# A change to a kernel

A Trainium2 kernel in raw Bass. Each change is traced through the code before it is run; then its result is given, and at the end why.

## The inputs

From the reference program:

~~~python
D_MODEL = 1024
BATCH = 1
SEQ = 256
DEPTH = 2
N_META = 16
BLOCK = 128
N_PAD = BLOCK - N_META
FOX_HEADS = 8
FOX_HEAD_DIM = D_MODEL // 16
FOX_WIDTH = FOX_HEADS * FOX_HEAD_DIM
GLA_HEADS = 4
GLA_WIDTH = D_MODEL // 2
GLA_DV = GLA_WIDTH // GLA_HEADS
GLA_DK = GLA_DV // 2
GLA_KWIDTH = GLA_HEADS * GLA_DK
GLA_GATE_RANK = 16
GLA_GATE_TEMP = 16.0
D_FF = ((8 * D_MODEL // 3 + 127) // 128) * 128
RMS_EPS = 1e-6
SPLIT_SIZES = (FOX_WIDTH, FOX_WIDTH, FOX_WIDTH, FOX_HEADS, GLA_KWIDTH, GLA_KWIDTH, GLA_WIDTH, GLA_GATE_RANK, GLA_WIDTH, D_MODEL, D_MODEL)
N_IN = 3 * FOX_WIDTH + FOX_HEADS + 2 * GLA_KWIDTH + 2 * GLA_WIDTH + GLA_GATE_RANK + 2 * D_MODEL
N_A_LAYERS = DEPTH // 2
N_B_LAYERS = DEPTH - N_A_LAYERS
MEM_TOKENS = 256
D_FF_2 = 2816
HEAD_DIM = 64
MEM_HEADS = 4
MEM_WIDTH = MEM_HEADS * HEAD_DIM
MLSTM_HEADS = 4
MLSTM_HEAD_DIM = 192
MLSTM_WIDTH = MLSTM_HEADS * MLSTM_HEAD_DIM
MLSTM_CHUNK = 128
CONV_WIDTH = 4
HEADS_PER_GROUP = 4
NUM_BUCKETS = 32
def setup_inputs(seed=0):
    out = dict(first_inputs(seed))
    for name, value in second_inputs(seed + 1).items():
        if name != "x":
            out[name + "_2"] = value
    return out
def setup_inputs(seed=0):
    import zlib
    import numpy as np
    out = dict(_drawn_inputs(seed))
    spreads = {}
    factors = {'g_gla_out': 2.799,
     'g_pre_ffn2': 3.656,
     'g_post_ffn2': 5.236,
     'ffn1_norm_2': 8.0,
     'ffn2_norm_2': 8.0,
     'mix_norm_2': 7.617,
     'mem_norm_2': 8.0,
     'mem_q_norm_2': 8.0,
     'mem_k_norm_2': 8.0,
     'a_h_norm_2': 41.966,
     'b_q_norm_2': 42.457,
     'kv_norm_2': 33.094,
     'kv_k_norm_2': 37.492,
     'rel_bias_2': 50.829}
    for name, (base, spread) in spreads.items():
        noise = np.random.default_rng([zlib.crc32(name.encode()), seed]).standard_normal(out[name].shape)
        drawn = base * np.exp(spread * noise) if base else spread * noise
        out[name] = __import__('jax').numpy.asarray(drawn.astype(out[name].dtype))
    for name, factor in factors.items():
        out[name] = (out[name] * factor).astype(out[name].dtype)
    return out
~~~

## The kernel

This version passes the check below. Parts that the changes do not touch are left out, as marked.

~~~python
import math
from contextlib import ExitStack
import numpy as np
import concourse.bass as bass
from concourse import mybir
F32 = mybir.dt.float32
F32R = mybir.dt.float32r
ALU = mybir.AluOpType
ACT = mybir.ActivationFunctionType
AX_X = mybir.AxisListType.X
P = 128
D = 1024
KD = D // P
SEQ = 256
N_META = 16
T1 = N_META + SEQ
# ... lines 17 to 20 left out
NEG = -1e30
RING = 7
# ... lines 23 to 28 stand in the diff
FOX_W = FOX_HEADS * HD
GLA_HEADS, GLA_DK, GLA_DV = 4, 64, 128
# ... lines 31 to 39 left out
DIL_HEADS = 4
# ... lines 41 to 108 left out
B_HEAD = [("bq", 0, s) for s in (0, 2, 4, 1)]
B_ORDER = [("bq", 0, 3), ("bq", 0, 5), ("mkv", 1, 0), ("bq", 0, 6), ("mkv", 1, 1), ("bq", 0, 7), ("mkv", 1, 2), ("mkv", 1, 3)]
B_NORMS = (B_HEAD + B_ORDER)[0:10]
B_GROUPS = [(0, (0, 1, 2)), (12, (3, 4, 5)), (None, (6,)), (24, (7,)), (None, (8,)), (28, (9,))]
B_GROUP_AT, B_GROUP_STEP = (2, 4, 5, 6, 7, 8), (1, 4, 5, 6, 7, 8)
B_UNIT_STEP, B_MEM_STEP, B_TURN_STEP = 3, 10, 10
B_IDLE, B_EARLY = 4, 4
B_ROW_AT = (4, 6, 8)
B_BANK = (0, 2, 3, 6, 1, 4, 5, 7)
# ... lines 118 to 149 left out
    for L in range(DEPTH):
# ... lines 151 to 192 left out
        self.first, self.banks = 0, 2
def weave(main, sides, count):
    count.step = 0
    for _ in main:
        count.step += 1
        for g in sides:
            next(g, None)
    for g in sides:
        for _ in g:
            for o in sides:
                if o is not g:
                    next(o, None)
# ... lines 205 to 217 left out
def program(nc, IN, out):
    ctx = ExitStack()
    sems = {}
    def S(name):
        if name not in sems:
            sems[name] = ctx.enter_context(nc.semaphore(name))
        return sems[name]
    E, A, V, G, Y = nc.tensor, nc.scalar, nc.vector, nc.gpsimd, nc.sync
    plan = weights(IN)
    UNITS = len(plan)
    AT = {key: u for u, (key, *_) in enumerate(plan)}
# ... lines 229 to 246 left out
    stat_a, stat_b, cols_a = fixed.take("stat_a", 8), fixed.take("stat_b", 8), fixed.take("cols_a", 8)
# ... lines 248 to 278 left out
    T = SEQ
# ... lines 280 to 282 left out
    k_sh = keep.take("k_sh", 6, T)
# ... lines 284 to 318 left out
    b_q = mb.take("b_q", 8, T)
    hd = mb.pair("hd", 6, T)
    b_km = mb.take("b_km", 2, T)
    b_vm = mb.take("b_vm", 2, 256)
    SSb = [mb.take(f"ssb{i}", 3 * T) for i in range(2)]
    PPb = [mb.take(f"ppb{i}", 3 * T) for i in range(3)]
    masks = CONST_AT["causal"][0]
    PTb = [mb.take(f"ptb{i}", 3 * T) for i in range(2)] + [cst[:, masks:masks + 3 * T]]
    dgb = [mb.take(f"dgb{i}", P) for i in range(2)]
# ... lines 328 to 341 left out
    bank = [ctx.enter_context(nc.psum_tensor(f"bank{i}", [P, 512], F32)) for i in range(8)]
    def C(name):
        a, w = CONST_AT[name]
        return cst[:, a:a + w]
# ... lines 346 to 357 left out
    def slab(t, u):
        _, _, rows, a, w = plan[u]
        return t[0:rows, u % RING, 0:a * w].rearrange("p (a b) -> p a b", a=a)
    def flat(t, u):
        _, _, rows, a, w = plan[u]
# ... lines 363 to 371 left out
        L, g = (i, 3) if kind == "m" else (i // 2, 1 + 4 * (i % 2))
# ... lines 373 to 396 left out
    MEM_UNITS = [(pair, i, t0, n, 2 * pair + hh, hh) for pair in range(2) for i, (t0, n) in enumerate(TOK_TILES2) for hh in range(2)]
    MEM_N = len(MEM_UNITS)
    B_UNITS_N = 2 * DIL_HEADS
# ... lines 400 to 402 left out
    def query_scale(at, pair, tile, hh):
        c0 = at + 4 * pair + 2 * tile + hh
        return rq[:, c0:c0 + 1]
# ... lines 406 to 414 stand in the diff
        pair, i, hh = n // 4, n // 2 % 2, n % 2
        return pair, i, hh, TOK_TILES2[i][0], TOK_TILES2[i][0] + P
    def mem_pair(m):
        return m // 2, m % 2, TOK_TILES2[m % 2][0]
    def b_raw(n):
        name, _, s = B_NORMS[n]
        return b_q[:, s, :] if name == "bq" else b_km[:, s, :]
    def sync_program():
# ... lines 423 to 427 left out
        for u, (key, pieces, rows, a, w) in enumerate(plan):
# ... lines 429 to 431 left out
            if u >= RING:
                Y.wait_ge(S("used"), u - RING + 1)
# ... lines 434 to 441 left out
    def gpsimd_program():
# ... lines 443 to 466 left out
        for L in range(DEPTH):
            u = AT["d", 2 * L, NF - 1]
            G.wait_ge(S("used"), u + 1)
# ... lines 470 to 479 left out
            ones = C("ones")[0:1, :].unsqueeze(1).broadcast_to([1, FOX_HEADS // 2, T1])
            for odd, r in ((0, 64), (1, 0)):
                for dst, row in ((qa, r + 1), (ka, r)):
                    G.dma_start(dst[row:row + 1, odd::2, :], ones).then_inc(S("aug"), 16)
# ... lines 484 to 489 left out
        G.wait_ge(S("used"), u + 1)
        G.dma_start(ms, IN["mem_2"][0].rearrange("(t p) d -> p t d", p=P)).then_inc(S("mem_in"), 16)
        u = AT["d", 4, NF - 1]
        G.wait_ge(S("used"), u + 1)
# ... lines 494 to 500 left out
        G.wait_ge(S("used"), u + 1)
# ... lines 502 to 509 left out
    def tensor_program():
# ... lines 511 to 518 stand in the diff
            E.wait_ge(lo_ready[u % RING], u // RING + 1)
            for k in K:
                mm(out_, w(k, 1), x(k, 0), False, False)
            for k in K:
                m = mm(out_, w(k, 0), x(k, 1), False, last and k == K[-1])
            return m
        def xin(cols):
            return lambda k, part: (xh, xl)[part][:, k, cols[0]:cols[1]]
        def slab_cols(u, c0, w):
            return lambda k, part: slab((whi, wlo)[part], u)[:, k, c0:c0 + w]
        def stat(cols, b, after=None):
# ... lines 530 to 544 left out
        def head(slabs, x, fill, stat_at=None):
            n = x(0, 0).shape[1]
            def low(k):
                E.wait_ge(S("xlo"), KD * fill + k + 1)
                for b, M, u in slabs:
                    m = mm(bank[b][0:M, 0:n], slab(whi, u)[:, k, 0:M], x(k, 1), False, k == KD - 1)
                    if k == KD - 1:
                        m.then_inc(S("used"), 1)
# ... lines 553 to 573 left out
        def next_bank():
            i = c.proj - c.first
            if c.banks == MIX_FIRST:
                before = [j for j in range(i) if MIX_BANKS[j] == MIX_BANKS[i]]
                if before:
                    E.wait_ge(S("evac"), c.first + before[-1] + 1)
# ... lines 580 to 585 left out
        def project(key, x, M=P):
# ... lines 587 to 589 left out
            products(bank[b][0:M, 0:n], u, slab_cols(u, 0, M), x).then_inc(S("used"), 1)
# ... lines 591 to 633 left out
        def ffn(F):
# ... lines 635 to 645 left out
            for j in range(J, NF):
# ... lines 647 to 673 left out
                if F == 7 and j in RES_AT:
# ... lines 675 to 679 left out
                    for k in range(4):
                        t0, d0 = N_META + q // 2 * P, 4 * (q % 2)
# ... lines 682 to 756 left out
        def mixer1(L):
            x, xq = xin(cols1), xin(out_cols1[L])
            q0, q1 = out_cols1[L]
            def main():
# ... lines 761 to 781 left out
            def gla():
# ... lines 783 to 834 left out
                for h in H:
# ... lines 836 to 849 left out
                    mm(bank[4][:, 0:T1], C("mean128"), (xa, ybuf[:, 5:7, :])[h % 2][:, 1, :], True, True).then_inc(S("go_ms"), 1)
                    yield
            tv0 = c.tv
            def fox():
# ... lines 854 to 857 left out
                for i in range(FOX_N + 3):
                    if i < FOX_N:
                        pair, tl, t0, n, h, hh, W = units[i]
# ... lines 861 to 863 left out
                        mm(bank[2][:, 0:W], qa[:, h, t0:t0 + P], ka[:, h, 0:W], True, True).then_inc(S("fox_s"), 1)
                    if 0 <= i - 2 < FOX_N:
                        pair, tl, t0, n, h, hh, W = units[i - 2]
# ... lines 867 to 875 left out
                    if 0 <= i - 3 < FOX_N:
                        pair, tl, t0, n, h, hh, W = units[i - 3]
# ... lines 878 to 883 left out
                        for st, (s0, ns) in enumerate(key_tiles(W)):
                            m = mm(bank[6][:, t0:t0 + n], fox_v(pair, st)[:, HD * hh:HD * hh + P],
                                   ybuf_pt[(i - 3) % 2][:, st * P:st * P + n], hh == 0 and st == 0, hh == 1 and s0 + ns == W)
                        m.then_inc(S("fox_pv"), 1)
                    yield
            weave(main(), [gla(), fox()], c)
            for s in range(4):
                for name in MIX_OUT[L]:
                    u, o = AT[name, L, s], ofp if name == "fo" else ogp
                    for q in range(2):
# ... lines 894 to 896 left out
                        elif s == q == 0 and name == "fo":
                            E.wait_ge(S("fox_o"), 4 * L + 4)
# ... lines 899 to 908 stand in the diff
                E.wait_ge(S("m_free"), KD * L + 6 + d % 2 + 1)
                products(bank[d][:, 0:out_cols[1] - out_cols[0]], u, slab_cols(u, 0, P), xin(out_cols)).then_inc(S("used"), 1)
        def mixer2a():
            x = xin(cols2)
            xm = lambda k, part: a_mp[part][:, k, :]
            tv0, hn0, out0 = c.tv, c.hn, c.out
            taken = lambda key: c.first + A_TAKEN[key] + 1
            def main():
# ... lines 917 to 928 left out
                for n, k in enumerate(A_CELL_ROWS):
# ... lines 930 to 945 left out
                    for d, u in enumerate(us):
                        m = mm(bank[A_BANK[d]][:, 0:T], slab(whi, u)[:, k, :], cellp[1][:, k, :], False, n == KD - 1)
                        if n == KD - 1:
                            m.then_inc(S("used"), 1)
                    yield
            def turns():
                for n, key in enumerate(A_VALUES):
                    while c.step < A_STEP[key] + 1:
                        yield
                    E.wait_ge(S("evac"), taken(key))
                    if c.tv > 0:
                        E.wait_ge(S("tv_c"), c.tv)
                    turn_values([vz[:, 0, :], vz[:, 1, :]], n % 2, TOK_TILES2, 6)
                    yield
            def norms():
                for n, key in enumerate(A_NORMS):
                    while c.step < A_STEP[key] + 2:
                        yield
                    E.wait_ge(S("hn_sq"), hn0 + n + 1)
                    if n > 1:
                        E.wait_ge(S("hn_rs"), hn0 + n - 1)
                    if c.mub > 0:
                        E.wait_ge(S("a_w"), 2 * c.mub)
                    if key[0] == "aq":
                        for tile in range(2):
                            m = mm(bank[A_NORM_BANK[n]][:, 2 * tile:2 * tile + 2], hsq[:, n % 2, tile * P:tile * P + P], C("mean64")[:, HALVES], True, True)
                    else:
                        m = mm(bank[A_NORM_BANK[n]][:, 0:T], C("mean64"), hsq[:, n % 2, :], True, True)
                        c.out += 1
                    m.then_inc(S("hn_ms"), 1)
                    c.hn += 1
                    yield
# ... lines 978 to 1029 left out
            def memory():
                for m, step in enumerate(A_MEM_AT):
                    pair, tl, t0 = mem_pair(m)
# ... lines 1033 to 1039 left out
                    for hh in range(2):
                        mm(bank[2][:, hh * T:hh * T + T], a_qm[:, pair, t0:t0 + P], a_km[:, 2 * pair + hh, :], True, True).then_inc(S("mem_s"), 1)
# ... lines 1042 to 1052 left out
                    if tl == 0:
                        E.wait_ge(S("tv_c"), tv0 + 1 + A_VALUES.index(("mkv", 2 + pair)))
# ... lines 1055 to 1062 left out
            xo = lambda k, part: cellp[part][:, k, :]
            for d in range(A_EARLY, KD):
                u = AT["awo", 0, d]
                products(bank[A_BANK[d]][:, 0:T], u, slab_cols(u, 0, P), xo).then_inc(S("used"), 1)
        def shared_kv():
# ... lines 1068 to 1070 left out
            def main():
                head_projects(keys[0:HEAD], x, FILL["kv"])
                yield
                for key in keys[HEAD:]:
                    project(key, x)
                    yield
                yield
            def norms():
                while c.step < 2:
                    yield
                for i in range(6):
                    E.wait_ge(S("hn_sq"), c.hn + 1)
                    E.wait_ge(S("hn_rs"), c.hn - 1)
                    mm(bank[6 + i % 2][:, 0:T], C("mean64"), ksq[:, i, :], True, True).then_inc(S("hn_ms"), 1)
                    c.hn += 1
                    c.out += 1
                    yield
            def turns():
                for i, step in enumerate(KV_TURN):
                    while c.step < step:
                        yield
                    E.wait_ge(S("evac"), c.first + KV_ORDER.index(6 + i) + 1)
                    if c.tv > 0:
                        E.wait_ge(S("tv_c"), c.tv)
                    turn_values(kzb, i % 2, TOK_TILES2, 5)
                    yield
            weave(main(), [norms(), turns()], c)
        def mixer2b():
            x = xin(cols2)
            xm = lambda k, part: b_mp[part][:, k, :]
            xo = lambda k, part: hd[part][:, k, :] if k < 6 else b_hm[part][:, k - 6, :]
            hn0, tv0, out0 = c.hn, c.tv, c.out
            def main():
                head_projects(B_HEAD, x, FILL["b"])
                yield
                for i, key in enumerate(B_ORDER, HEAD):
                    if key[0] == "mkv":
                        E.wait_ge(S("mp_lo"), 2 * KD)
                    if i >= HEAD + 2:
                        E.wait_ge(S("evac"), c.proj - 1)
# ... lines 1111 to 1122 stand in the diff
            def norms():
                for q, (at, members) in enumerate(B_GROUPS):
                    while c.step < B_GROUP_AT[q]:
                        yield
                    E.wait_ge(S("hn_sq"), hn0 + members[-1] + 1)
                    if q == 0:
                        E.wait_ge(S("evac"), c.first + 1)
                    else:
                        E.wait_ge(S("hn_rs"), hn0 + q)
                    if at is None:
                        m = mm(bank[7][:, 0:T], C("mean64"), bsq[:, members[0] % 6, :], True, True)
                    else:
                        for j, n in enumerate(members):
                            for tile in range(2):
                                m = mm(bank[7][:, 4 * j + 2 * tile:4 * j + 2 * tile + 2], bsq[:, n % 6, tile * P:tile * P + P], C("mean64")[:, HALVES], True, True)
                    m.then_inc(S("hn_ms"), 1)
            def turns():
                for s in range(2):
                    while c.step < B_TURN_STEP + s:
                        yield
                    E.wait_ge(S("evac"), c.first + 10 + s + 1)
                    E.wait_ge(S("hn_rs"), hn0 + len(B_GROUPS))
                    E.wait_ge(S("tv_c"), c.tv)
                    turn_values([b_vz[:, 0, :], b_vz[:, 1, :]], s, TOK_TILES2, 7)
            def scores(b):
                pair, i, groups = B_BATCHES[b]
                t0 = TOK_TILES2[i][0]
                W = t0 + P
                E.wait_ge(S("evac"), c.first + (3, 6)[pair])
# ... lines 1152 to 1160 stand in the diff
                for n in range(B_UNITS_N + 3):
                    while c.step < B_UNIT_STEP + n:
# ... lines 1163 to 1168 stand in the diff
                        E.wait_ge(S("b_c"), n - 2)
                        if pair == 1 and i == 0:
                            E.wait_ge(S("b_out"), 3)
                        for g in range(3):
                            for k in range(ns):
                                for hh in range(2):
                                    v = (4 * g + 2 * pair + hh) * HD
                                    m = mm(b_outs(g)[half_rows(hh), t0:t0 + P], v_sh[:, k, v:v + HD],
# ... lines 1177 to 1191 stand in the diff
                        yield
                    m, odd = i // 2, i % 2
                    if not odd and m < MEM_PAIRS:
# ... lines 1195 to 1201 stand in the diff
                            R = half_rows(hh)
# ... lines 1203 to 1211 stand in the diff
                                ins = mm(bank[1][:, hh * T + st * P:hh * T + st * P + P], b_pp[(m - 1) % 2][:, hh, st * P:st * P + P], dgm[hh], True, True)
                        ins.then_inc(S("mem_t"), 1)
                    if odd and m > 0:
                        pair, tl, t0 = mem_pair(m - 1)
# ... lines 1216 to 1218 left out
                        elif tl == 0:
                            E.wait_ge(S("mem_o"), 2 + pair)
                        for st in range(2):
                            for hh in range(2):
                                v = (2 * pair + hh) * HD
                                ins = mm(bank[7][half_rows(hh), t0:t0 + P], b_vm[:, st, v:v + HD], b_pt[(m - 1) % 2][:, hh, st * P:st * P + P], st == 0, st == 1)
                                if st == 1:
                                    ins.then_inc(S("mem_pv"), 1)
            weave(main(), [norms(), turns(), dilated(), memory()], c)
            E.wait_ge(S("mem_o"), 4)
# ... lines 1229 to 1235 stand in the diff
        E.wait_ge(S("par0"), 16)
        E.transpose(bank[0][0:P, 0:16], g1[0:16, :], ident[0:16, 0:16]).then_inc(S("gain_t"), 1)
        turn_rows()
        E.wait_ge(S("gains"), 1)
        for L in range(DEPTH):
# ... lines 1241 to 1253 left out
    def scalar_program():
# ... lines 1255 to 1265 left out
        def hi_until(n):
            while c.hi < min(n, UNITS):
                u = c.hi
                A.wait_ge(full[u % RING], full_at[u])
                if u >= RING:
                    A.wait_ge(S("used"), u - RING + 1)
                A.activation(flat(whi, u), flat(wraw, u), ACT.Copy).then_inc(S("hi"), 1)
# ... lines 1273 to 1275 left out
        def squares(src, n, ready, part=range(KD)):
# ... lines 1277 to 1297 left out
        def in_squares(name, cols, part=range(KD)):
            squares(lambda k: hT[:, k, cols[0]:cols[1]], cols[1] - cols[0], lambda k: wait_h(A, H_OF_FILL[name], k), part)
        def fill_high(name, cols, k):
            wait_h(A, H_OF_FILL[name], k)
            dst = b_mp[0][:, k, :] if name == "kv" else xh[:, k, cols[0]:cols[1]]
            A.activation(dst, hT[:, k, cols[0]:cols[1]], ACT.Copy, scale=fill_gain(name)(k)).then_inc(S("xhi"), 1)
# ... lines 1304 to 1406 left out
        def mixer1(L):
            q0, q1 = out_cols1[L]
            def main():
# ... lines 1410 to 1567 left out
        def mixer2a():
# ... lines 1569 to 1587 left out
            def main():
# ... lines 1589 to 1616 left out
            def turns():
                for key in A_VALUES:
                    while c.step < A_STEP[key] + 1:
                        yield
                    name, s = key
                    if name == "av":
                        turned([a_v[:, i, s * P:s * P + P] for i in range(2)], TOK_TILES2, 6)
                    else:
                        turned([a_vm[:, 3 * HD * (2 * i + s - 2):3 * HD * (2 * i + s - 2) + 4 * HD].rearrange("p (b c) -> p b c", c=P)[:, :, 0:HD]
                                for i in range(2)], TOK_TILES2, 6, True)
                    yield
            def norms():
                for n, key in enumerate(A_NORMS):
                    while c.step < A_STEP[key] + 2:
                        yield
                    A.wait_ge(S("hn_ms"), hn0 + n + 1)
                    if key[0] == "aq":
                        rsqrt(rq[:, 24 + 4 * key[1]:28 + 4 * key[1]], bank[A_NORM_BANK[n]][:, 0:4], "hn_rsq")
                    else:
                        rsqrt(hsq[:, n % 2, :], bank[A_NORM_BANK[n]][:, 0:T], "hn_rsq")
                    c.hn += 1
                    yield
# ... lines 1639 to 1646 left out
            def silus():
                for h in range(ML_HEADS):
# ... lines 1649 to 1653 left out
                    R = slice(r0, r0 + n)
# ... lines 1655 to 1690 left out
            def memory():
                for m, step in enumerate(A_MEM_AT):
                    pair, tl, t0 = mem_pair(m)
# ... lines 1694 to 1719 left out
        def shared_kv():
            def square(s):
                A.wait_ge(S("evac"), c.first + KV_ORDER.index(s) + 1)
                A.activation(ksq[:, s, :], kraw[:, s, :], ACT.Square).then_inc(S("hn_sq"), 1)
            def main():
                c.first = c.proj
                in_squares("kv", cols2)
                hi_until(AT["kv", 0, 0] + HEAD + 1)
                stat(cols2, 7)
                for s in range(HEAD):
                    square(s)
                yield
                for i, s in enumerate(KV_ORDER[HEAD:]):
                    ahead(("kv", 0, s))
                    if s < 6:
                        square(s)
                    fill_high("f6", cols2, i)
                    yield
                yield
            def norms():
                while c.step < 2:
                    yield
                for i in range(6):
                    A.wait_ge(S("hn_ms"), c.hn + 1)
                    rsqrt(ksq[:, i, :], bank[6 + i % 2][:, 0:T], "hn_rsq")
                    c.hn += 1
                    yield
            def turns():
                for s, step in enumerate(KV_TURN):
                    while c.step < step:
                        yield
                    turned([v_sh[:, i, s * P:s * P + P] for i in range(2)], TOK_TILES2, 5)
                    yield
# ... lines 1753 to 1756 left out
        def mixer2b():
            hn0 = c.hn
            def square(n):
                A.wait_ge(S("evac"), c.first + n + 1)
                A.activation(bsq[:, n % 6, :], b_raw(n), ACT.Square).then_inc(S("hn_sq"), 1)
            def main():
# ... lines 1763 to 1781 left out
            def norms():
                for q, (at, members) in enumerate(B_GROUPS):
                    while c.step < B_GROUP_STEP[q]:
                        yield
                    A.wait_ge(S("hn_ms"), hn0 + q + 1)
                    if at is None:
                        rsqrt(bsq[:, members[0] % 6, :], bank[7][:, 0:T], "hn_rsq")
                    else:
                        rsqrt(rq[:, at:at + 4 * len(members)], bank[7][:, 0:4 * len(members)], "hn_rsq")
            def turns():
                for s in range(2):
# ... lines 1793 to 1799 stand in the diff
                    for e in B_SCALES[n]:
                        z = e % 2
                        A.wait_ge(S("b_r"), e + 1)
# ... lines 1803 to 1808 stand in the diff
                        if n >= 5:
                            A.wait_ge(S("b_pv"), n - 3 - n % 2)
                        ins = A.activation(pt[:, 0:min(cut, 4 * P)], bank[2][:, 0:min(cut, 4 * P)], ACT.Copy)
# ... lines 1812 to 1818 stand in the diff
                        if e >= 3:
                            A.wait_ge(S("b_t"), e - 2)
# ... lines 1821 to 1834 stand in the diff
                        yield
                    m, odd = i // 2, i % 2
                    stats = (stat_b, cols_a)
                    if odd and m < MEM_PAIRS:
# ... lines 1839 to 1841 left out
                        for hh in range(2):
                            ins = A.activation(dgm[hh], ident, ACT.Copy, scale=stats[m % 2][:, 6 + hh:7 + hh])
                        ins.then_inc(S("mem_d"), 1)
                    if not odd and m > 0:
# ... lines 1846 to 1848 left out
                        A.activation(b_pt[(m - 1) % 2], bank[1].rearrange("p (a t) -> p a t", a=2), ACT.Copy).then_inc(S("mem_c"), 1)
                    if not odd and m < MEM_PAIRS:
                        A.wait_ge(S("mem_nm"), MEM_PAIRS + m + 1)
                        if m == 0:
                            A.wait_ge(S("used"), AT["mkv", 1, 3] + 1)
                        elif m >= 2:
                            A.wait_ge(S("mem_t"), MEM_PAIRS + m - 1)
                        exp_ln()
                        for hh in range(2):
                            pair, tl, t0 = mem_pair(m)
                            A.activation(b_pp[m % 2][:, hh, :], bank[4 + hh][:, 0:T], ACT.Exp, bias=stats[m % 2][:, 2 + hh:3 + hh], scale=query_scale(24, pair, tl, hh),
                                         accum_out=stats[m % 2][:, 4 + hh:5 + hh]).then_inc(S("mem_e"), 1)
                    if odd and m > 0:
                        pair, tl, t0 = mem_pair(m - 1)
                        if tl == 1:
                            A.wait_ge(S("mem_pv"), MEM_N + 2 * m)
                            A.activation(b_hm[0][:, pair, :], bank[7][:, 0:T], ACT.Copy).then_inc(S("mem_oh"), 1)
            def squares_of():
                for i in range(HEAD, len(B_NORMS)):
# ... lines 1868 to 1874 stand in the diff
                if d > 0:
                    fill_high("f7", cols2, d - 1)
# ... lines 1877 to 1888 left out
        for L in range(DEPTH):
# ... lines 1890 to 1899 left out
    def vector_program():
# ... lines 1901 to 1968 left out
        def to_lo(dst, src, hi, ready, n):
            V.wait_ge(S(ready), n)
            return V.tensor_tensor(dst, src, hi.bitcast(F32), ALU.subtract)
# ... lines 1972 to 2088 left out
                        V.tensor_tensor(zb[i % 2][:, 0:w], b[:, 0:w], scaled, ALU.mult).then_inc(S("evac"), 1)
                    else:
                        V.tensor_copy(zb[i % 2][:, 0:w], b[:, 0:w]).then_inc(S("evac"), 1)
# ... lines 2092 to 2108 left out
                V.tensor_tensor(rst2[0:GATE_RANK, :], b[0:GATE_RANK, 0:T1], rst[0:GATE_RANK, :], ALU.mult).then_inc(S("evac"), 1)
                b = took(("gq", L, 0))
                V.scalar_tensor_tensor(gq[:, 0, :], b[:, 0:T1], GLA_DK ** -0.5, rst, ALU.mult, ALU.mult).then_inc(S("evac"), 1)
                b = took(("gq", L, 1))
                V.scalar_tensor_tensor(gq[:, 1, :], b[:, 0:T1], GLA_DK ** -0.5, rst, ALU.mult, ALU.mult).then_inc(S("evac"), 1)
                for q in range(2):
                    b = took(("gk", L, q))
                    V.tensor_tensor(gk[:, q, :], b[:, 0:T1], rst, ALU.mult).then_inc(S("evac"), 1)
# ... lines 2117 to 2127 left out
                    V.scalar_tensor_tensor(dst[64:128, 2 * s + 1, a0:a1], b[64:128, 0:a1 - a0], scale, rst[64:128, a0:a1], ALU.mult, ALU.mult).then_inc(S("evac"), 1)
# ... lines 2129 to 2141 left out
                        own(V.tensor_tensor_scan(cum, C("ones")[H8, :], cum, 0.0, ALU.mult, ALU.add))
# ... lines 2143 to 2148 left out
                            own(V.tensor_tensor_scan(z, C("ones"), z, 0.0, ALU.mult, ALU.add))
# ... lines 2150 to 2155 left out
                    V.tensor_tensor(gr[:, i, q0:q1], b[:, 0:q1 - q0], rst[:, q0:q1], ALU.mult).then_inc(S("evac"), 1)
# ... lines 2157 to 2162 left out
                    V.tensor_tensor(smh[:, i, q0:q1], b[:, 0:q1 - q0], rst[:, q0:q1], ALU.mult).then_inc(S("evac"), 1)
# ... lines 2164 to 2329 left out
        def mixer2a():
# ... lines 2331 to 2370 left out
                V.tensor_tensor(cf, b[32:36, 0:T], rst[H4, N_META:T1], ALU.mult).then_inc(S("evac"), 1)
# ... lines 2372 to 2412 left out
                own(V.tensor_tensor_scan(cf, C("ones")[H4, 0:T], cf, 0.0, ALU.mult, ALU.add))
# ... lines 2414 to 2417 left out
                own(V.tensor_tensor_scan(mu, C("ones")[H4, 0:T], ci, 0.0, ALU.mult, ALU.max))
# ... lines 2419 to 2439 left out
            def norms():
                for n, key in enumerate(A_NORMS):
# ... lines 2442 to 2448 left out
                    else:
                        rsqrt(hsq[:, n % 2, :], bank[A_NORM_BANK[n]][:, 0:T], "hn_rs")
                        V.wait_ge(S("hn_rs"), hn0 + n + 1)
                        for hh in range(2):
                            R = slice(64 * hh, 64 * hh + 64)
# ... lines 2454 to 2458 left out
            def cells():
                for h in range(ML_HEADS):
# ... lines 2461 to 2489 left out
                    for q, (i, r0, n) in enumerate(A_PIECES[h]):
                        R = slice(r0, r0 + n)
                        ins = V.scalar_tensor_tensor(cell[i][R], bank[3][R, q * T:q * T + T], gain3[R, i:i + 1], tmp[R, 1, :], ALU.mult, ALU.mult)
                    ins.then_inc(S("a_cn"), 1)
            def memory():
                for m, step in enumerate(A_MEM_AT):
                    pair, tl, t0 = mem_pair(m)
# ... lines 2497 to 2529 left out
        def shared_kv():
# ... lines 2531 to 2533 left out
                V.tensor_tensor(kraw[:, s, :], b[:, 0:T], rs, ALU.mult).then_inc(S("evac"), 1)
            def main():
# ... lines 2536 to 2550 left out
                        V.tensor_tensor(kzb[s % 2], b[:, 0:T], rs, ALU.mult).then_inc(S("evac"), 1)
# ... lines 2552 to 2554 left out
            def norms():
                while c.step < 3:
                    yield
                for i in range(6):
                    V.wait_ge(S("hn_rsq"), c.hn + 1)
                    V.wait_ge(S("evac"), c.first + KV_ORDER.index(i) + 1)
                    rsqrt(ksq[:, i, :], bank[6 + i % 2][:, 0:T], "hn_rs")
                    V.wait_ge(S("hn_rs"), c.hn + 1)
                    V.scalar_tensor_tensor(k_sh[:, i, :], kraw[:, i, :], gain2[:, 77:78], ksq[:, i, :], ALU.mult, ALU.mult).then_inc(S("hn_out"), 1)
                    c.hn += 1
                    yield
# ... lines 2566 to 2569 left out
        def mixer2b():
            hn0 = c.hn
            rs = rst[:, N_META:T1]
            def take(i):
                name, _, s = key = (B_HEAD + B_ORDER)[i]
                V.wait_ge(S("used"), AT[key] + 1)
# ... lines 2576 to 2585 left out
            def main():
# ... lines 2587 to 2605 left out
            def norms():
                for q, (at, members) in enumerate(B_GROUPS):
                    while c.step < B_GROUP_STEP[q]:
                        yield
                    V.wait_ge(S("hn_rsq"), hn0 + q + 1)
                    if at is None:
                        n = members[0]
                        rsqrt(bsq[:, n % 6, :], bank[7][:, 0:T], "hn_rs")
                        V.wait_ge(S("hn_rs"), hn0 + q + 1)
                        V.wait_ge(S("evac"), c.first + n + 1)
                        V.scalar_tensor_tensor(b_raw(n), b_raw(n), gain2[:, 75:76], bsq[:, n % 6, :], ALU.mult, ALU.mult).then_inc(S("hn_out"), 1)
                    else:
                        rsqrt(rq[:, at:at + 4 * len(members)], bank[7][:, 0:4 * len(members)], "hn_rs")
                        V.wait_ge(S("hn_rs"), hn0 + q + 1)
            def add_bias(b):
                pair, i, groups = B_BATCHES[b]
                W = TOK_TILES2[i][0] + P
                if b == 0:
                    V.wait_ge(S("bias_in"), 16 * 12)
                V.wait_ge(S("b_s"), 2 * b + 2)
                V.wait_ge(S("hn_rs"), hn0 + pair + 1)
# ... lines 2627 to 2633 stand in the diff
            def greatest(hh, W, added):
                mx, nm = (stat_a[:, 4 * hh + y:4 * hh + y + 1] for y in range(2))
                V.wait_ge(S("b_sb"), added)
# ... lines 2637 to 2668 stand in the diff
                        yield
                    m, odd = i // 2, i % 2
                    stats = (stat_b, cols_a)[m % 2]
                    if odd and m < MEM_PAIRS:
                        V.wait_ge(S("mem_e"), MEM_N + 2 * m + 2)
                        V.reciprocal(stats[:, 6:8], stats[:, 4:6]).then_inc(S("mem_r"), 1)
# ... lines 2675 to 2682 left out
                        V.scalar_tensor_tensor(stats[:, 2:4], stats[:, 0:2], -1.0, rq[:, c0:c0 + 2], ALU.mult, ALU.mult).then_inc(S("mem_nm"), 1)
                    if odd and m > 0:
# ... lines 2685 to 2691 stand in the diff
                    lo_until(AT["g", 7, 0] + HEAD)
                add_out(d, ("bo", 0, d), "f7", B_BANK)
# ... lines 2694 to 2707 left out
        for L in range(DEPTH):
# ... lines 2709 to 2744 left out
~~~

## The check

Each version is built for the chip and then run in the instruction-level simulator with its race detector on. The run must end, and the outputs must be finite and agree with the reference within bounds. A version can fail by a data race, a semaphore race, a deadlock, NaN or inf, wrong values, a read of memory that it has not written, or a refusal by the build. The simulator fills memory that was never written with NaN and refuses most reads of bytes that still belong to an earlier tile. The race detector takes semaphore waits and drains, with what follows from them, as order. Queue order serves between TensorE's matmuls and transposes, except in the row-tile case below; on another engine it does not order a compute instruction's write after an earlier compute instruction's read, whatever the distance. It also counts as data races, when nothing orders them, two engines on one PSUM bank and 32-partition quadrant, reads included; two matmuls from different row tiles of one tiling mode into one bank and quadrant; and two Pool instructions in which different Q7 cores both read or both write the same 16 partitions, the cores being counted from each operand's start partition. A wait on an engine's compute instruction covers its earlier compute instructions. Most reads of SBUF or PSUM bytes last written under another tensor's name are refused, padding included.

## Change 1, to the kernel above

~~~diff
--- before.py
+++ after.py
@@ -23,6 +23,7 @@
 SLOT = 1024
 LEAD = 4
 AWAKE = 8
+MIX_AWAKE = (0, 6)
 HEAD = 4
 TAIL = 3
 FOX_HEADS, HD = 8, 64
@@ -406,9 +407,12 @@
     HALVES = slice(63, 65)
     def half_rows(hh):
         return slice(64 * hh, 64 * hh + 64)
-    B_BATCHES = [(0, 0, range(3)), (0, 1, range(2)), (0, 1, range(2, 3)), (1, 0, range(3)), (1, 1, range(2)), (1, 1, range(2, 3))]
-    B_BATCH_STEP = (0, 2, 3, 4, 6, 7)
-    B_SCALES = [(), (0,), (1,), (), (2, 3), (4,), (5,), (), (6, 7), (), ()]
+    B_BATCHES = [(0, 0, range(3)), (0, 1, range(2)), (0, 1, range(2, 3)), (1, 0, range(3)), (1, 1, range(3))]
+    B_BATCH_STEP = (0, 2, 3, 4, 6)
+    B_SCALES = [(), (0,), (1,), (), (2, 3), (4,), (5,), (6,), (7,), (), ()]
+    B_PAIR_DONE = (6, 10)
+    def b_score(hh, j, W):
+        return bank[hh][:, j * W:j * W + W] if j * W < 512 else bank[HEAD + hh][:, 0:W]
     def b_outs(g):
         return (bank[3][:, 0:T], bank[3][:, T:2 * T], bank[6][:, T:2 * T])[g]
     def b_unit(n):
@@ -511,8 +515,7 @@
         c = Count()
         def mm(out_, lhsT, rhs, first, last):
             return E.matmul(out_, lhsT, rhs, start=first, stop=last, skip_group_check=True)
-        def products(out_, u, w, x, n_k=KD, first=True, last=True, k0=0):
-            K = range(k0, k0 + n_k)
+        def products(out_, u, w, x, K=range(KD), first=True, last=True):
             E.wait_ge(S("hi"), u + 1)
             for k in K:
                 mm(out_, w(k, 0), x(k, 0), first and k == K[0], False)
@@ -899,10 +902,12 @@
                         elif s == q == 0:
                             E.wait_ge(S("evac"), c.proj)
                             E.wait_ge(S("go_out"), 4 * L + 4)
-                        m = products(bank[b][:, 0:q1 - q0], u, slab_cols(u, q * P, P), lambda k, part: o[part][:, k, q0:q1], n_k=4)
+                        m = products(bank[b][:, 0:q1 - q0], u, slab_cols(u, q * P, P), lambda k, part: o[part][:, k, q0:q1], range(4))
                         m.then_inc(S("used") if q == 1 else S("m_half"), 1)
             out_cols = out_cols1[L]
             E.wait_ge(S("m_free"), KD * L + 6)
+            for _ in range(MIX_AWAKE[L]):
+                mm(bank[0][:, 0:SEQ], C("mean1024"), C("ones")[:, 0:SEQ], True, True)
             head([(d, P, AT["wo", L, d]) for d in range(HEAD)], xin(out_cols), FILL[f"y{L}"])
             for d in range(HEAD, KD):
                 u = AT["wo", L, d]
@@ -1111,12 +1116,17 @@
                     c.proj += 1
                     products(b_bank(i)[:, 0:T], AT[key], slab_cols(AT[key], 0, P), xm if key[0] == "mkv" else x).then_inc(S("used"), 1)
                     yield
-                for _ in range(B_IDLE):
+                for z in range(B_IDLE):
+                    if z == B_IDLE - 1:
+                        E.wait_ge(S("b_sb"), 2 * len(B_BATCHES))
+                        E.wait_ge(S("b_out"), 3)
+                        u = AT["bo", 0, 0]
+                        products(bank[B_BANK[0]][:, 0:T], u, slab_cols(u, 0, P), xo, (0, 2, 4), last=False)
                     yield
                 E.wait_ge(S("b_out"), 6)
                 for d in range(B_EARLY):
                     u = AT["bo", 0, d]
-                    products(bank[B_BANK[d]][:, 0:T], u, slab_cols(u, 0, P), xo, n_k=6, last=False)
+                    products(bank[B_BANK[d]][:, 0:T], u, slab_cols(u, 0, P), xo, (1, 3, 5) if d == 0 else range(6), first=d > 0, last=False)
                     yield
                 yield
                 yield
@@ -1152,9 +1162,11 @@
                 if b > 0:
                     E.wait_ge(S("b_sb"), 2 * b)
                 for j, g in enumerate(groups):
+                    if j * W >= 512:
+                        E.wait_ge(S("evac"), c.first + 12)
                     for hh in range(2):
                         R = half_rows(hh)
-                        m = mm(bank[hh][:, j * W:j * W + W], b_q[R, 2 * g + pair, t0:t0 + P], k_sh[R, 2 * g + pair, 0:W], True, True)
+                        m = mm(b_score(hh, j, W), b_q[R, 2 * g + pair, t0:t0 + P], k_sh[R, 2 * g + pair, 0:W], True, True)
                         if g == groups[-1]:
                             m.then_inc(S("b_s"), 1)
             def dilated():
@@ -1163,6 +1175,15 @@
                         yield
                     if n in B_BATCH_STEP:
                         scores(B_BATCH_STEP.index(n))
+                    if 0 <= n - 2 < B_UNITS_N:
+                        i = b_unit(n - 2)[1]
+                        E.wait_ge(S("b_d"), n - 1)
+                        if n - 2 > 0:
+                            E.wait_ge(S("b_c"), n - 2)
+                        for q in range(3 * (i + 1)):
+                            o = bank[2][:, q * P:q * P + P] if q < 4 else bank[6][:, (q - 4) * P:(q - 3) * P]
+                            m = mm(o, PPb[(n - 2) % 3][:, q * P:q * P + P], dgb[(n - 2) % 2], True, True)
+                        m.then_inc(S("b_t"), 1)
                     if 0 <= n - 3 < B_UNITS_N and n % 2 == 0:
                         pair, i, _, t0, W = b_unit(n - 3)
                         ns = i + 1
@@ -1177,15 +1198,6 @@
                                            PTb[(n - 4 + hh) % 3][:, (g * ns + k) * P:(g * ns + k) * P + P], k == 0, k == ns - 1)
                                     if g == 2 and k == ns - 1:
                                         m.then_inc(S("b_pv"), 1)
-                    if 0 <= n - 2 < B_UNITS_N:
-                        i = b_unit(n - 2)[1]
-                        E.wait_ge(S("b_d"), n - 1)
-                        if n - 2 > 0:
-                            E.wait_ge(S("b_c"), n - 2)
-                        for q in range(3 * (i + 1)):
-                            o = bank[2][:, q * P:q * P + P] if q < 4 else bank[6][:, (q - 4) * P:(q - 3) * P]
-                            m = mm(o, PPb[(n - 2) % 3][:, q * P:q * P + P], dgb[(n - 2) % 2], True, True)
-                        m.then_inc(S("b_t"), 1)
             def memory():
                 for i in range(2 * MEM_PAIRS + 2):
                     while c.step < B_MEM_STEP + i:
@@ -1195,7 +1207,7 @@
                         pair, tl, t0 = mem_pair(m)
                         E.wait_ge(S("hn_out"), out0 + 1 + pair)
                         if m == 0:
-                            E.wait_ge(S("evac"), c.first + 12)
+                            E.wait_ge(S("b_sb"), 2 * len(B_BATCHES))
                         else:
                             E.wait_ge(S("mem_e"), MEM_N + 2 * m)
                         for hh in range(2):
@@ -1203,9 +1215,7 @@
                             mm(bank[4 + hh][:, 0:T], b_q[R, 6 + pair, t0:t0 + P], b_km[R, pair, :], True, True).then_inc(S("mem_s"), 1)
                     if not odd and m > 0:
                         E.wait_ge(S("mem_d"), m)
-                        if m == 1:
-                            E.wait_ge(S("b_sb"), 2 * len(B_BATCHES))
-                        else:
+                        if m > 1:
                             E.wait_ge(S("mem_c"), MEM_PAIRS + m - 1)
                         for hh in range(2):
                             for st in range(2):
@@ -1229,7 +1239,7 @@
             for d in range(KD):
                 u = AT["bo", 0, d]
                 if d < B_EARLY:
-                    products(bank[B_BANK[d]][:, 0:T], u, slab_cols(u, 0, P), xo, n_k=2, first=False, k0=6).then_inc(S("used"), 1)
+                    products(bank[B_BANK[d]][:, 0:T], u, slab_cols(u, 0, P), xo, (6, 7), first=False).then_inc(S("used"), 1)
                 else:
                     products(bank[B_BANK[d]][:, 0:T], u, slab_cols(u, 0, P), xo).then_inc(S("used"), 1)
         E.wait_ge(S("in"), 64)
@@ -1793,7 +1803,7 @@
                     while c.step < B_TURN_STEP + s:
                         yield
                     turned([b_vm[:, i, s * P:s * P + P] for i in range(2)], TOK_TILES2, 7)
-            def dilated():
+            def scales():
                 for n in range(B_UNITS_N + 3):
                     while c.step < B_UNIT_STEP + n:
                         yield
@@ -1803,6 +1813,14 @@
                         if e >= 2:
                             A.wait_ge(S("b_t"), e - 1)
                         A.activation(dgb[z], C("flip"), ACT.Copy, scale=stat_a[:, 4 * z + 3:4 * z + 4]).then_inc(S("b_d"), 1)
+            def output(pair, g):
+                if g == 1:
+                    A.wait_ge(S("b_out"), 3 * pair + 1)
+                A.activation(hd[0][:, 2 * g + pair, :], b_outs(g), ACT.Copy).then_inc(S("b_oh"), 1)
+            def dilated():
+                for n in range(B_UNITS_N + 3):
+                    while c.step < B_UNIT_STEP + n:
+                        yield
                     if 0 <= n - 2 < B_UNITS_N:
                         pt, cut = PTb[(n - 2) % 3], 3 * P * (b_unit(n - 2)[1] + 1)
                         A.wait_ge(S("b_t"), n - 1)
@@ -1812,7 +1830,11 @@
                         if cut > 4 * P:
                             ins = A.activation(pt[:, 4 * P:cut], bank[6][:, 0:cut - 4 * P], ACT.Copy)
                         ins.then_inc(S("b_c"), 1)
-                    exps = () if n >= B_UNITS_N or n % 4 == 2 else (n - 1, n) if n % 4 == 3 else (n,)
+                    if n in B_PAIR_DONE:
+                        A.wait_ge(S("b_pv"), n - 2)
+                        for g in (0, 2):
+                            output(B_PAIR_DONE.index(n), g)
+                    exps = () if n >= B_UNITS_N or n == 2 else (2, 3) if n == 3 else (n,)
                     for e in exps:
                         z, W = e % 2, b_unit(e)[4]
                         A.wait_ge(S("b_nm"), e + 1)
@@ -1821,14 +1843,8 @@
                         exp_ln()
                         A.activation(PPb[e % 3][:, 0:3 * W], SSb[z][:, 0:3 * W], ACT.Exp, bias=stat_a[:, 4 * z + 1:4 * z + 2],
                                      accum_out=stat_a[:, 4 * z + 2:4 * z + 3]).then_inc(S("b_e"), 1)
-                    if 0 <= n - 3 < B_UNITS_N:
-                        pair, i, hh = b_unit(n - 3)[0:3]
-                        if i == 1 and hh == 1:
-                            A.wait_ge(S("b_pv"), n - 2)
-                            for g in (0, 2, 1):
-                                if g == 1:
-                                    A.wait_ge(S("b_out"), 3 * pair + 1)
-                                A.activation(hd[0][:, 2 * g + pair, :], b_outs(g), ACT.Copy).then_inc(S("b_oh"), 1)
+                    if n in B_PAIR_DONE:
+                        output(B_PAIR_DONE.index(n), 1)
             def memory():
                 for i in range(2 * MEM_PAIRS + 2):
                     while c.step < B_MEM_STEP + i:
@@ -1868,7 +1884,7 @@
                     while c.step < i - 2:
                         yield
                     square(i)
-            weave(main(), [norms(), squares_of(), turns(), dilated(), memory()], c)
+            weave(main(), [scales(), squares_of(), norms(), turns(), dilated(), memory()], c)
             c.proj += 12
             for d in range(KD):
                 ahead(("bo", 0, d))
@@ -2627,7 +2643,7 @@
                 for hh in range(2):
                     h = 2 * pair + hh
                     for j, g in enumerate(groups):
-                        ins = V.scalar_tensor_tensor(SSb[hh][:, g * W:g * W + W], bank[hh][:, j * W:j * W + W], query_scale(12 * pair, g, i, hh),
+                        ins = V.scalar_tensor_tensor(SSb[hh][:, g * W:g * W + W], b_score(hh, j, W), query_scale(12 * pair, g, i, hh),
                                                      bias[:, 4 * g + h, T - W:T], ALU.mult, ALU.add)
                     ins.then_inc(S("b_sb"), 1)
                     yield hh
@@ -2637,32 +2653,45 @@
                 own(V.reduce_max(mx, SSb[hh][:, 0:3 * W], AX_X))
                 wait_own()
                 V.tensor_scalar(nm, mx, -1.0, None, ALU.mult).then_inc(S("b_nm"), 1)
+            def scales():
+                for n in range(B_UNITS_N + 3):
+                    while c.step < B_UNIT_STEP + n:
+                        yield
+                    for e in B_SCALES[n]:
+                        z = e % 2
+                        V.wait_ge(S("b_e"), e + 1)
+                        V.reciprocal(stat_a[:, 4 * z + 3:4 * z + 4], stat_a[:, 4 * z + 2:4 * z + 3]).then_inc(S("b_r"), 1)
+            def output(pair, j, g):
+                s = 2 * g + pair
+                to_lo(hd[1][:, s, :], b_outs(g), hd[0][:, s, :], "b_oh", 3 * pair + j + 1).then_inc(S("b_out"), 1)
             def dilated():
                 adding = None
                 for n in range(B_UNITS_N + 3):
                     while c.step < B_UNIT_STEP + n:
                         yield
-                    for e in B_SCALES[n]:
-                        z = e % 2
-                        V.wait_ge(S("b_e"), e + 1)
-                        V.reciprocal(stat_a[:, 4 * z + 3:4 * z + 4], stat_a[:, 4 * z + 2:4 * z + 3]).then_inc(S("b_r"), 1)
                     if n in B_BATCH_STEP:
                         b = B_BATCH_STEP.index(n)
                         adding = add_bias(b)
                         if n % 4 == 0:
                             greatest(next(adding), P, 2 * b + 1)
+                        elif n < HEAD:
+                            for hh in adding:
+                                if n == 3:
+                                    greatest(hh, T, 2 * b + hh + 1)
                         else:
-                            for hh in adding:
-                                if n % 4 == 3:
-                                    greatest(hh, T, 2 * b + hh + 1)
+                            greatest(next(adding), T, 2 * b + 1)
+                            next(adding)
+                    elif n == B_UNITS_N - 1:
+                        greatest(1, T, 2 * b + 2)
+                        output(0, 2, 1)
                     elif n < B_UNITS_N:
                         greatest(next(adding), P, 2 * b + 2)
-                    if 0 <= n - 3 < B_UNITS_N:
-                        pair, i, hh = b_unit(n - 3)[0:3]
-                        if i == 1 and hh == 1:
-                            for j, g in enumerate((0, 2, 1)):
-                                s = 2 * g + pair
-                                to_lo(hd[1][:, s, :], b_outs(g), hd[0][:, s, :], "b_oh", 3 * pair + j + 1).then_inc(S("b_out"), 1)
+                    if n in B_PAIR_DONE:
+                        pair = B_PAIR_DONE.index(n)
+                        for j, g in enumerate((0, 2)):
+                            output(pair, j, g)
+                        if pair == 1:
+                            output(1, 2, 1)
             def memory():
                 for i in range(2 * MEM_PAIRS + 2):
                     while c.step < B_MEM_STEP + i:
@@ -2685,7 +2714,7 @@
                         pair, tl, t0 = mem_pair(m - 1)
                         if tl == 1:
                             to_lo(b_hm[1][:, pair, :], bank[7][:, 0:T], b_hm[0][:, pair, :], "mem_oh", 2 + pair + 1).then_inc(S("mem_o"), 1)
-            weave(main(), [norms(), dilated(), memory()], c)
+            weave(main(), [scales(), norms(), dilated(), memory()], c)
             for d in range(KD):
                 ahead(("bo", 0, d))
                 if d == KD - 1:
~~~

### Trace

1. The hunks in order.
   - Constants: adds `MIX_AWAKE`. `B_BATCHES` shrinks from 6 to 5, and `B_SCALES` and `B_BATCH_STEP` change. `b_score` sends a third W=256 score to `bank[4+hh]`.
   - `products` takes a range `K`. The mixer1 output gets warm-up matmuls in bank 0.
   - Mixer2b main: an early partial `("bo",0,0)` into bank 0 with K=(0,2,4).
   - Tensor `scores`: an extra wait on `evac`.
   - Tensor `dilated`: the `b_t` block (banks 2 and 6) moves ahead of the `b_pv` block (banks 3 and 6).
   - Tensor `memory`: the waits on `evac` and `b_sb` move.
   - Scalar: `scales` is split off, `output` is added, and the output copies of g=0 and g=2 move ahead of the exps. The weave order changes.
   - Vector: the same split. The last output of pair 0 moves to n=7.

2. `products`. The default `range(KD)` gives 0..7 and `range(4)` replaces `n_k=4`. `k == K[0]` and `k == K[-1]` work on tuples. For d=0 the K sets (0,2,4), (1,3,5), (6,7) cover all eight. `first` is true only in the first, because `first=d > 0` is False for d=0 in the second. The split holds.

3. `MIX_AWAKE`: for L=1, six matmuls write `bank[0][:, 0:256]` before `head`. Is bank 0 free then? `head` is about to start bank 0 itself, after `E.wait_ge(S("m_free"), KD * L + 6)`, and the new matmuls come after that same wait. They have start=True and are overwritten by `head`'s own first matmul, whose lines are left out. Whether `head` holds a further wait is not visible, so nothing is concluded from it.

4. Scores. Batch 4 runs at n=6 with W=256: j=0,1 fill bank hh columns 0:512, and j=2 goes to `bank[4+hh][:, 0:256]`. Other batches: W=128 with j≤2 ends at 384, and batches 1 and 2 have j≤1. The j=2 write waits for `evac` at `c.first + 12`. E issues item 11 in its main at step 9, before the sides of step 9 (n=6). Vector's main is left out. The group steps (item n normed at n-1) fit an evacuation at step n-2, which is step 9 for item 11, ahead of `add_bias`. No cycle appears in the printed lines.

5. `b_sb` counts: five batches give 10. Batch 4 waits for 8, reached at vector n=5. `memory` m=0 writes banks 4 and 5 after `b_sb` ≥ 10, so vector's reads there are finished. At m=1 bank 1 is covered by that same earlier wait on E.

6. `greatest` at n=6 handles hh=0 (added 9), then `next(adding)` adds hh=1. At n=7 it runs `greatest(1, T, 10)`, with b still 4. At n=5 it takes the elif branch for P with 2*3+2=8. `b_nm` reaches 8 in unit order. Scalar exps run 0, 1, none at n=2, (2,3), 4, 5, 6, 7. `B_SCALES` follows each exp by a step, giving `b_r` 1..8. This closes.

7. The moved tensor block. At step n, E now issues the transposes of unit n-2 first:
   `E.wait_ge(S("b_d"), n - 1)`, `E.wait_ge(S("b_c"), n - 2)`, and for q≥4 `bank[6][:, (q - 4) * P:(q - 3) * P]`, then `b_t` becomes n-1.
   Only then does the PV block follow with `E.wait_ge(S("b_c"), n - 2)`. It writes `b_outs(g)`, where g=2 is `bank[6][:, T:2 * T]`. Does scalar's copy of bank 6 for unit n-2 lie between them, unordered?

8. n=4 by hand. Unit 2 has i=1, so q runs 0..5 and q=4,5 fill bank 6 columns 0:256. E raises `b_t` to 3. Scalar at n=4 has cut=768. It waits for `b_t` ≥ 3, and the `b_pv` wait is skipped because n<5. It copies `bank[2][:, 0:512]`, then `bank[6][:, 0:256]`, and only then increments `b_c` to 3.
   E goes on to the PV of units 0 and 1, which needs only `b_c` ≥ 2, the copy of unit 1. `pair == 1 and i == 0` is false. Its g=2 matmuls write bank 6 columns 256:384, rows 0–63 and 64–127.
   So the TensorE write and the ScalarE read touch bank 6 in all four quadrants. E's write does not wait for `b_c` 3, and the scalar read does not wait for `b_pv`.

9. Could another chain order them? Scalar's bank 6 read follows only `b_t` 3, issued before the PV. E's wait before the PV covers scalar work up to unit 1. The first E wait for `b_c` 3 is at n=5, in the transposes of unit 3, after the PV. Scalar's first wait on `b_pv` is at n=5. Nothing orders the pair in either direction. In the old order the PV came first and `b_t` 3 after it, so scalar's read followed the PV; the next bank 6 write, at n=5, waited for `b_c` 3.
   The Trainium skill's PSUM page says two engines on one bank and quadrant collide even at disjoint columns, so separate columns do not save this.

10. Other trips. At n=6, unit 4 has i=0 and uses bank 2 alone; PV writes banks 3 and 6. No clash there. At n=8, unit 6 uses bank 6 again, but scalar first waits for `b_pv` ≥ 5. That increment belongs to the hh=0, g=2 matmul; the hh=1, g=2 matmul (rows 64–127) raises 6 and follows it. Scalar's bank 6 read is still unordered with that last matmul. This is a second, narrower instance. At n=10 no transposes remain.

11. Hang check of the reorder: scalar at n=6 needs `b_pv` 3, then 4. E's PV at n=6 needs `b_c` 4, given at scalar n=5. At n=8 the PV needs `b_out` 3, given by vector n=7 after scalar's third `b_oh` at n=6. Scalar's `output(0, 1)` needs `b_out` 1 from vector n=6, whose earlier work needs `b_s` 10, issued by E before its transposes. No cycle.

12. The early `bo` product at step 13 waits for `b_sb` 10 and `b_out` 3. Its operands `hd[..][:, 0/2/4]` are the pair 0 outputs, ready by then, and bank 0 has been read out.

13. Weighing: the arithmetic and the semaphore totals hold and no deadlock shows. The fault met first is at n=4 of mixer2b, where scalar's copy out of `bank[6][:, 0:256]` and the PV matmuls into `bank[6][:, T:2*T]` have no order on any schedule. The forecast is a report of a PSUM bank race from the race detector.

Verdict before the run: it fails with a data race (chance of passing: 4 in 100).

### Result

The version failed with a data race.

~~~text
PsumBankConflict: PSUM bank conflict (core 0): Activation READ(bank6) and the earlier PE WRITE(bank6) both use PSUM bank 6, partitions 0-31, and nothing orders them: the earlier instruction is PE instruction #16068 and engine Activation is only synchronized with PE instructions through #16063.
Prior Instruction I-20324 :  PE Matmult out=[dt.float32@bank6_set+256:[[512, 64], [1, 128]]] in=[dt.float32@ptb0_150_set+256:[[768, 128], [1, 128]], dt.float32@v_sh_106_set+512:[[1536, 128], [1, 64]]] start_tensor_calc=True stop_tensor_calc=True tile_size=(128, 64) tile_position=(0, 0)  update:S[b_pv]++1
Current Instruction I-26484 : ACT Activation out=[dt.float32@cst_60_set+1424:[[3392, 128], [1, 256]]] in=[dt.float32@bank6_set:[[512, 128], [1, 256]], 0, 1, 0] func=ActivationFunctionType.Copy  update:S[b_c]++1
~~~

## Trying a fix

Steps 8 and 9 found this. The message's PE write with `S[b_pv]++1`, #16068 in `bank6_set+256`, is the n=4 PV; the Activation read of `bank6_set`, 256 columns, is the second copy, synchronized only through #16063. Step 10's n=8 case needs the same wait.

~~~diff
--- before.py
+++ after.py
@@ -1829,4 +1829,5 @@
                         ins = A.activation(pt[:, 0:min(cut, 4 * P)], bank[2][:, 0:min(cut, 4 * P)], ACT.Copy)
                         if cut > 4 * P:
+                            A.wait_ge(S("b_pv"), n - 2 - n % 2)
                             ins = A.activation(pt[:, 4 * P:cut], bank[6][:, 0:cut - 4 * P], ACT.Copy)
                         ins.then_inc(S("b_c"), 1)
~~~

The bank 6 copies at n=4, 5, 8, 9 now wait for `b_pv` 2, 2, 6, 6, the whole latest PV block. That block needs only `b_c` 2 or 6, given one step earlier, and at n=8 also `b_out` 3, so no cycle arises. Later bank 6 writes already wait for `b_c`. The moved transposes stay first. The main risk is a second fault hidden later, such as the early `bo` product's weight slabs, which rest on lines left out. Chance of passing: 83 in 100.

The patched version passed the check.

The pass bears out the cause and the missing order; the patched version was not run on a chip. It cures the fault: at n=4 and n=8 the bank 6 copy follows the whole PV block. At n=5 and n=9 the wait adds no order, since `b_t` there already follows that block. It gives up the overlap of the bank 6 copy with PV, but keeps the moved transposes. The n=8 wait was not run alone.

## Why change 1 failed

The deciding rule is that two engines on one PSUM bank and quadrant need an order even at disjoint columns. It stands in the check and in the Trainium skill's PSUM page. Before the change the PV matmuls stood ahead of the increment of `b_t`, so ScalarE's wait for `b_t` covered them. If the accesses overlap, a chip raises `PSUM_COLLISION` and can return wrong data; not run there.

The trace in hindsight. The forecast was right. Steps 8 and 9 decided it and hold. Step 10's second instance also recounts: at n=8, `n - 3 - n % 2` is 5, and the hh=1 matmul raises `b_pv` to 6. It was not run alone; the patched version removes it, because the bank 6 copy at n=8 waits for `b_pv` ≥ 6. Steps 3 and 4 rest on left-out lines, `head` and VectorE's main. The patched version keeps both pieces of code and passes, which settles those doubts for the simulator.

To carry over. When a TensorE block whose semaphore releases a PSUM reader is moved ahead of another TensorE block, check by bank and quadrant, not by column, whether the block now behind it writes a bank which that reader uses.
